# A change to a kernel

A Trainium2 kernel in Tile. Each change is traced through the code before it is run; then its result is given, and at the end why.

## The inputs

From the reference program:

~~~python
D_MODEL = 2048
BATCH = 1
SEQ = 256
DEPTH = 1
LRU_WIDTH = D_MODEL
LRU_HEADS = 16
LRU_HEAD_DIM = LRU_WIDTH // LRU_HEADS
CONV_W = 4
LRU_C = 8.0
HEAD_DIM = 128
N_Q_HEADS = 16
N_KV_HEADS = 4
GQA_GROUP = N_Q_HEADS // N_KV_HEADS
WINDOW = 128
ATTN_WIDTH = N_Q_HEADS * HEAD_DIM
KV_WIDTH = N_KV_HEADS * HEAD_DIM
N_BRANCHES = 2
C_IN = 2 * LRU_WIDTH + ATTN_WIDTH + 2 * KV_WIDTH + N_BRANCHES * D_MODEL
SPLITS = tuple(np.cumsum([LRU_WIDTH, LRU_WIDTH, ATTN_WIDTH, KV_WIDTH, KV_WIDTH]).tolist())
FFN_HIDDEN = int(math.ceil(8 * D_MODEL / 3 / 256) * 256)
N_MOD = 6
EPS = 1e-6
kernel_name = "hybrid_rglru_swa_sink_adaln_block"
_drawn_inputs = setup_inputs
def setup_inputs(seed: int = 0) -> dict:
    key = jax.random.key(seed)
    ks = jax.random.split(key, 24)
    f32 = jnp.float32
    def nrm(k, shape, scale):
        return jax.random.normal(k, shape, f32) * scale
    a0 = jax.random.uniform(ks[11], (DEPTH, LRU_WIDTH), f32, 0.9, 0.999)
    p0 = a0 ** (1.0 / LRU_C)
    lru_lambda = jnp.log(p0) - jnp.log1p(-p0)
    return {
        "x": nrm(ks[0], (BATCH, SEQ, D_MODEL), 1.0),
        "c": nrm(ks[1], (BATCH, D_MODEL), 1.0),
        "ada_w": nrm(ks[2], (DEPTH, D_MODEL, N_MOD * D_MODEL), D_MODEL ** -0.5),
        "ada_b": nrm(ks[3], (DEPTH, N_MOD * D_MODEL), 0.01),
        "norm1_g": 1.0 + nrm(ks[4], (DEPTH, D_MODEL), 0.02),
        "w_in": nrm(ks[5], (DEPTH, D_MODEL, C_IN), D_MODEL ** -0.5),
        "b_in": nrm(ks[6], (DEPTH, C_IN), 0.01),
        "conv_w": nrm(ks[7], (DEPTH, CONV_W, LRU_WIDTH), CONV_W ** -0.5),
        "conv_b": nrm(ks[8], (DEPTH, LRU_WIDTH), 0.01),
        "lru_wa": nrm(ks[9], (DEPTH, LRU_HEADS, LRU_HEAD_DIM, LRU_HEAD_DIM), LRU_HEAD_DIM ** -0.5),
        "lru_ba": nrm(ks[10], (DEPTH, LRU_WIDTH), 0.01),
        "lru_wx": nrm(ks[12], (DEPTH, LRU_HEADS, LRU_HEAD_DIM, LRU_HEAD_DIM), LRU_HEAD_DIM ** -0.5),
        "lru_bx": nrm(ks[13], (DEPTH, LRU_WIDTH), 0.01),
        "lru_lambda": lru_lambda,
        "sinks": nrm(ks[14], (DEPTH, N_Q_HEADS), 0.5),
        "w_lru_out": nrm(ks[15], (DEPTH, LRU_WIDTH, D_MODEL), LRU_WIDTH ** -0.5),
        "w_attn_out": nrm(ks[16], (DEPTH, ATTN_WIDTH, D_MODEL), ATTN_WIDTH ** -0.5),
        "w_o": nrm(ks[17], (DEPTH, D_MODEL, D_MODEL), D_MODEL ** -0.5),
        "norm2_g": 1.0 + nrm(ks[18], (DEPTH, D_MODEL), 0.02),
        "w_ffn_in": nrm(ks[19], (DEPTH, D_MODEL, 2 * FFN_HIDDEN), D_MODEL ** -0.5),
        "w_ffn_out": nrm(ks[20], (DEPTH, FFN_HIDDEN, D_MODEL), FFN_HIDDEN ** -0.5),
        "final_g": 1.0 + nrm(ks[21], (D_MODEL,), 0.02),
    }
def setup_inputs(seed=0):
    import zlib
    import numpy as np
    out = dict(_drawn_inputs(seed))
    spreads = {}
    factors = {'ada_b': 2.782,
     'norm1_g': 4.259,
     'b_in': 4.816,
     'conv_b': 5.821,
     'lru_ba': 40.35,
     'lru_bx': 27.97,
     'sinks': 7.97,
     'norm2_g': 4.583,
     'final_g': 7.701}
    for name, (base, spread) in spreads.items():
        noise = np.random.default_rng([zlib.crc32(name.encode()), seed]).standard_normal(out[name].shape)
        drawn = base * np.exp(spread * noise) if base else spread * noise
        out[name] = __import__('jax').numpy.asarray(drawn.astype(out[name].dtype))
    for name, factor in factors.items():
        out[name] = (out[name] * factor).astype(out[name].dtype)
    return out
~~~

## The kernel

This version passes the check below. Parts that the changes do not touch are left out, as marked.

~~~python
import math
from contextlib import ExitStack
import concourse.bass as bass
import concourse.tile as tile
from concourse import mybir
from concourse.masks import make_identity
from concourse._compat import with_exitstack
F32 = mybir.dt.float32
F32R = mybir.dt.float32r
AF = mybir.ActivationFunctionType
ALU = mybir.AluOpType
AX = mybir.AxisListType
PSUM = bass.MemoryType.PSUM
P = 128
D = 2048
S = 256
NK = D // P
HID = 5632
NH = HID // P
EPS = 1e-6
NEG = -1.0e30
QK = 128 ** -0.5
CH = 1024
V_C, V_N1, V_N2 = 0, 16, 32
V_BIN = 48
V_CW = V_BIN + 88
V_CB = V_CW + 64
V_BA, V_BX, V_LAM = V_CB + 16, V_CB + 32, V_CB + 48
V_ADA = V_CB + 64
V_SINK = V_ADA + 96
NV = V_SINK + 16
SL_U, SL_LG, SL_Q, SL_K, SL_V, SL_GL, SL_GA = 0, 4, 8, 12, 13, 14, 18
ADA_L = (2, 4, 3, 5)
PIECES = ((0, 3), (3, 7), (7, 11), (11, 16))
AHEAD, N_HI, N_LO, N_ADA, N_B4 = 6, 4, 3, 3, 24
SLACK = 1.5
T_PE, T_DVE, T_ACT = 2.62 / 1024, 1.13 / 1024, 0.95 / 1024
@with_exitstack
def hybrid_layer(
    ctx: ExitStack, tc, vecs, x_t, ada_s, ada_l, w_in, bv_row, lru_w, w_lru, w_att, w_o,
    w_f1, w_f2a, w_f2b, w_f2c, fg_row, out,
):
    nc = tc.nc
    ctx.enter_context(tc.manual_schedule())
    const = ctx.enter_context(tc.tile_pool(name="const", bufs=1))
    wp = ctx.enter_context(tc.tile_pool(name="wp", bufs=1))
    hp = ctx.enter_context(tc.tile_pool(name="hp", bufs=2))
    bp = ctx.enter_context(tc.tile_pool(name="bp", bufs=N_B4))
    ap_ = ctx.enter_context(tc.tile_pool(name="ap", bufs=1))
    sp = ctx.enter_context(tc.tile_pool(name="sp", bufs=2))
    ps_w = ctx.enter_context(tc.tile_pool(name="ps_w", bufs=4, space=PSUM))
    ps_m = ctx.enter_context(tc.tile_pool(name="ps_m", bufs=4, space=PSUM))
    dp = ctx.enter_context(tc.tile_pool(name="dp", bufs=1, space=bass.MemoryType.DRAM))
    used = {"b4": 0, "m": 0}
    room = {"b4": N_B4 - 2, "m": 4}
    def free(b4=0, m=0):
        used["b4"] -= b4
        used["m"] -= m
    def b4(name, dt=F32, shape=(4, S)):
        used["b4"] += 1
        return bp.tile([P, *shape], dt, tag="b4", name=name)
    def wtile(name):
        return ps_w.tile([P, 2, S], F32, tag="w", name=name)
    def mtile(name):
        used["m"] += 1
        return ps_m.tile([P, 512], F32, tag="m", name=name)
    def f32(ap):
        return ap.bitcast(F32)
    def rows(t):
        return slice(t * P, (t + 1) * P)
    vec = const.tile([P, NV], F32, name="vec")
    nc.sync.dma_start(vec, vecs)
    def load_x(name):
        ts = []
        for q in range(4):
            t = b4(f"{name}{q}")
            nc.sync.dma_start(t, x_t[:, 4 * q:4 * q + 4, :])
            ts.append(t)
        return ts
    xT = load_x("xT")
    cact = const.tile([P, NK], F32, name="cact")
    nc.scalar.activation(cact, vec[:, V_C:V_C + NK], AF.Silu)
    ident = const.tile([P, P], F32, name="ident")
    make_identity(nc, ident)
    ones = const.tile([P, P], F32, name="ones")
    nc.vector.memset(ones, 1.0)
    mask = const.tile([P, 256], F32, name="mask")
# ... lines 88 to 92 left out
    nc.gpsimd.affine_select(
        out=mask[:, P:256], in_=mask[:, P:256], compare_op=ALU.is_ge, fill=NEG, base=0,
        pattern=[[-1, P]], channel_multiplier=1,
    )
    eps_t = const.tile([P, 1], F32, name="eps_t")
    nc.vector.memset(eps_t, EPS)
    clock = {"pe": 0.0, "dve": 0.0, "act": 0.0}
    def charge(dve=0.0, act=0.0):
        clock["dve"] = max(clock["dve"], clock["pe"]) + dve
        clock["act"] = max(clock["act"], clock["pe"]) + act
    posts = []
    sides = []
    def run_posts():
        for g in list(posts):
            try:
                charge(*next(g))
            except StopIteration:
                posts.remove(g)
    class Side:
        def __init__(self, gen, most=1):
            self.gen, self.most = gen, most
            self.cost = next(gen)
        def fits(self):
            c = self.cost
            return all(n == 0 or used[k] + n <= room[k] for k, n in zip(("b4", "m"), c[2:4])) and (len(c) < 5 or c[4]())
        def advance(self):
            if self.cost is None or not self.fits():
                return False
            charge(*self.cost[:2])
            self.cost = next(self.gen, None)
            return True
        def finish(self):
            while self.advance():
                pass
            assert self.cost is None
    def run_sides(end):
        for s in sides:
            for _ in range(s.most):
                if s.cost is None:
                    break
                if (
                    max(clock["dve"], clock["pe"]) + s.cost[0] > end + SLACK
                    or max(clock["act"], clock["pe"]) + s.cost[1] > end + SLACK
                    or not s.advance()
                ):
                    break
    items = []
    live = {}
    at = {"load": 0, "hi": 0, "lo": 0}
    def do_load(i):
        src, cols = items[i][0], items[i][1]
        raw = wp.tile([P, CH], F32, tag="raw", name=f"raw{i}", bufs=AHEAD - 1)
        nc.sync.dma_start(raw[:, :cols], src)
        live[i] = [raw, None, None]
    def do_hi(i):
        cols, keep = items[i][1], items[i][4]
        if keep:
            hi = b4(f"hi{i}", F32R, (CH,))
        else:
            hi = wp.tile([P, CH], F32R, tag="hi", name=f"hi{i}", bufs=N_HI)
        nc.scalar.copy(hi[:, :cols], live[i][0][:, :cols])
        charge(0, cols * T_ACT)
        live[i][1] = hi
    def do_lo(i):
        cols, keep = items[i][1], items[i][4]
        if keep:
            lo = b4(f"lo{i}", F32R, (CH,))
        else:
            lo = wp.tile([P, CH], F32R, tag="lo", name=f"lo{i}", bufs=N_LO)
        raw, hi = live[i][0], live[i][1]
        nc.vector.tensor_tensor(lo[:, :cols], raw[:, :cols], f32(hi[:, :cols]), op=ALU.subtract)
        charge(cols * T_DVE, 0)
        live[i][2] = lo
        live[i][0] = None
    def upto(what, fn, n):
        while at[what] < min(n, len(items)):
            fn(at[what])
            at[what] += 1
    def step(i):
        _, cols, mm, post, _, weight = items[i]
        end = clock["pe"] + cols * T_PE * weight
        run_posts()
        upto("load", do_load, i + AHEAD)
        upto("hi", do_hi, i + N_HI)
        upto("lo", do_lo, i + N_LO)
        _, hi, lo = live.pop(i)
        mm(hi, lo)
        run_sides(end)
        clock["pe"] = end
        if post is not None:
            posts.append(post())
    def mm3(ps, l, r, start, stop):
        (lh, ll), (rh, rl) = l, r
        nc.tensor.matmul(ps, lhsT=lh, rhs=rh, start=start, stop=False, skip_group_check=True)
        nc.tensor.matmul(ps, lhsT=lh, rhs=rl, start=False, stop=False, skip_group_check=True)
        nc.tensor.matmul(ps, lhsT=ll, rhs=rh, start=False, stop=stop, skip_group_check=True)
    def add_slab(slab, name, act, k0, k1, post, in_rows=False, before=None):
        banks = []
        def products(a, b):
            def go(hi, lo):
                if a == k0:
                    if before is not None:
                        before()
                    banks.extend(wtile(f"{name}_{k0}_{i}") for i in range(2))
                for kt in range(a, b):
                    first, last = kt == k0, kt == k1 - 1
                    ah, al = act(kt)
                    c0 = (kt - a) * 512
                    if in_rows:
                        w = (hi[:, c0:c0 + 512], lo[:, c0:c0 + 512])
                        for t in range(2):
                            mm3(
                                banks[t].rearrange("p j n -> p (j n)"), (ah[:, rows(t)], al[:, rows(t)]), w, first, last
                            )
                    else:
                        for f in range(4):
                            cs = slice(c0 + f * P, c0 + (f + 1) * P)
                            mm3(
                                banks[f // 2][:, f % 2, :], (hi[:, cs], lo[:, cs]), (ah, al), first and f % 2 == 0, last
                            )
            return go
        for a in range(k0, k1, 2):
            b = min(a + 2, k1)
            items.append((
                slab[:, a * 512:b * 512], (b - a) * 512, products(a, b), (lambda: post(banks)) if b == k1 else None,
                False, 1,
            ))
    modc = const.tile([P, 6, NK], F32, name="modc")
    def add_bias(m, cols, n, k0):
        dst = modc[:, m, k0:k0 + n]
        vb = V_ADA + m * NK + k0
        nc.vector.tensor_tensor(dst, cols, vec[:, vb:vb + n], op=ALU.add)
        if m in (1, 4):
            g = (V_N1 if m == 1 else V_N2) + k0
            nc.vector.scalar_tensor_tensor(dst, dst, 1.0, vec[:, g:g + n], op0=ALU.add, op1=ALU.mult)
    def col_sums(pa, n, name):
        cols = mtile(name)
        for f in range(n):
            nc.tensor.matmul(
                cols[:, f:f + 1], lhsT=pa[:, f * P:(f + 1) * P], rhs=ones[:, 0:1],
                start=f == 0, stop=True, skip_group_check=True,
            )
        return cols
    def ada_dot(src, w, name, bufs=N_ADA, tags=("araw",) * N_ADA):
        n = NK * w // CH
        src = src.rearrange("(c p n) -> c p n", p=P, n=CH)
        got = []
        def fetch(c):
            tag = tags[c % bufs]
            raw = wp.tile([P, CH], F32, tag=tag, name=f"{name}_{c}", bufs=N_ADA if tag == "araw" else AHEAD - 1)
            nc.sync.dma_start(raw, src[c])
            got.append(raw)
        yield 0, 0
        for c in range(bufs - 1):
            fetch(c)
        yield CH * T_DVE, 0
        pa = ap_.tile([P, 2048], F32, tag="pal", name=name)[:, :w]
        for c in range(n):
            if c + bufs - 1 < n:
                fetch(c + bufs - 1)
            raw, c0 = got[c], 0
            while c0 < CH:
                kt, w0 = divmod(c * CH + c0, w)
                m = min(CH - c0, w - w0)
                r, p = raw[:, c0:c0 + m], pa[:, w0:w0 + m]
                if kt == 0:
                    nc.vector.tensor_scalar(p, r, cact[:, 0:1], None, op0=ALU.mult)
                else:
                    nc.vector.scalar_tensor_tensor(p, r, cact[:, kt:kt + 1], p, op0=ALU.mult, op1=ALU.add)
                c0 += m
            got[c] = None
            if c < n - 1:
                yield CH * T_DVE, 0
        yield 0, 0, 0, 1
        return pa
    h_hi = hp.tile([P, NK, S], F32R, tag="h", name="h_hi")
    h_lo = hp.tile([P, NK, S], F32R, tag="h", name="h_lo")
    hact = lambda kt: (h_hi[:, kt, :], h_lo[:, kt, :])
    normed = {}
    def x_norm(q, rx):
        nc.vector.tensor_tensor(xT[q], xT[q], rx.unsqueeze(1).broadcast_to([P, 4, S]), op=ALU.mult)
        normed[q] = True
    FIRST = N_ADA + AHEAD - 1, ("raw",) * (AHEAD - 1) + ("araw",) * N_ADA
    def ada_start(i):
        k0, k1 = PIECES[i]
        n = k1 - k0
        pa = yield from ada_dot(ada_s[k0 * 2 * P * D:k1 * 2 * P * D], 2 * n * P, f"as{i}", *(FIRST if i == 0 else ()))
        cols = col_sums(pa, 2 * n, f"mc{i}")
        qs = [q for q in range(k0 // 4, (k1 - 1) // 4 + 1) if q not in normed]
        yield 0.2 + 1.13 * len(qs), 0
        add_bias(1, cols[:, 0:n], n, k0)
        add_bias(0, cols[:, n:2 * n], n, k0)
        free(m=1)
        for q in qs:
            x_norm(q, rx)
        for k in range(k0, k1, 2):
            yield 0, 0.7 * min(2, k1 - k)
            ts_ = []
            for kt in range(k, min(k + 2, k1)):
                tj = sp.tile([P, S], F32, tag="t2", name=f"hx{kt}")
                nc.scalar.activation(
                    tj, xT[kt // 4][:, kt % 4, :], AF.Identity,
                    bias=modc[:, 0, kt:kt + 1], scale=modc[:, 1, kt:kt + 1],
                )
                nc.scalar.copy(h_hi[:, kt, :], tj)
                ts_.append((kt, tj))
            yield 0.33 * len(ts_), 0
            for kt, tj in ts_:
                nc.vector.tensor_tensor(h_lo[:, kt, :], tj, f32(h_hi[:, kt, :]), op=ALU.subtract)
    START = [s + g for g in range(4) for s in (SL_U, SL_LG)] + [SL_K, SL_V] + list(range(SL_Q, SL_Q + 4))
    ready = set()
    acc = {}
    def start_post(i, s):
        def post(banks):
            if i == 0:
                acc[s] = b4(f"acc{s}")
            a = acc[s]
            if i > 0:
                for b in range(2):
                    a2 = a[:, 2 * b:2 * b + 2, :]
                    nc.vector.tensor_tensor(a2, banks[b], a2, op=ALU.add)
                yield 1.2, 0
            elif s == SL_V:
                for b in range(2):
                    nc.vector.tensor_tensor(
                        a[:, 2 * b:2 * b + 2, :], banks[b], bvb.rearrange("p (j n) -> p j n", n=S), op=ALU.add
                    )
                yield 1.2, 0
            else:
                for f in range(4):
                    v = V_BIN + 4 * s + f
                    nc.scalar.activation(a[:, f, :], banks[f // 2][:, f % 2, :], AF.Identity, bias=vec[:, v:v + 1])
                yield 0, 1.6
            if i == 0 and s == SL_V:
                free(b4=1)
            if i == len(PIECES) - 1:
                ready.add(s)
        return post
    start_sides = {}
    def piece_ready(i):
        def before():
            start_sides[i].finish()
            sides[:] = [s for s in sides if s is not start_sides[i]]
            if i + 1 < len(PIECES):
                start_sides[i + 1] = Side(ada_start(i + 1), 2)
                sides.insert(0, start_sides[i + 1])
            else:
                free(b4=4)
                sides.extend([*mix, ada_mid])
        return before
# ... lines 343 to 349 left out
    def ada_vec(m):
        pa = yield from ada_dot(ada_l[ADA_L.index(m)], D, f"al{m}")
        if m != 5:
            cols = col_sums(pa, NK, f"mcl{m}")
            yield 0.2, 0
            add_bias(m, cols[:, 0:NK], NK, 0)
            free(m=1)
            return
        for c in range(4):
            if c:
                yield 0.8, 0
            dgs = []
            for j in range(4):
                b = V_ADA + m * NK + 4 * c + j
                dg = sp.tile([P, P], F32, tag="dg", name=f"dg{c}{j}", bufs=4)
                nc.vector.tensor_scalar(dg, ident, vec[:, b:b + 1], None, op0=ALU.mult)
                dgs.append(dg)
            yield 0, 0, 0, 1
            pb = mtile(f"pb{c}")
            cs = slice(c * 512, (c + 1) * 512)
            nc.tensor.matmul(pb, lhsT=ones, rhs=pa[:, cs], start=True, stop=False, skip_group_check=True)
            for j in range(4):
                nc.tensor.matmul(
                    pb[:, j * P:(j + 1) * P], lhsT=ones, rhs=dgs[j], start=False, stop=True, skip_group_check=True
                )
            yield 0, 0.55
            nc.scalar.copy(pa[:, cs], pb)
            free(m=1)
        bcs[m] = pa
    def chain(ms):
        for m in ms:
            yield from ada_vec(m)
    nsp = const.tile([P, NK], F32, name="nsp")
    psp = const.tile([P, NK], F32, name="psp")
    def decay():
        lam = vec[:, V_LAM:V_LAM + NK]
        e_ = sp.tile([P, NK], F32, tag="sm", name="e_")
        z_ = sp.tile([P, NK], F32, tag="sm2", name="z_")
        w_ = sp.tile([P, NK], F32, tag="sm3", name="w_")
        yield 0.2, 0
        nc.vector.tensor_scalar(e_, lam, -1.0, None, op0=ALU.mult)
        nc.vector.tensor_tensor(z_, e_, lam, op=ALU.max)
        yield 0, 1.5
        nc.scalar.activation(z_, z_, AF.Exp, scale=-1.0)
        yield 1, 0
        nc.vector.tensor_scalar(w_, z_, 2.0, None, op0=ALU.add)
        nc.vector.reciprocal(w_, w_)
        nc.vector.tensor_tensor(z_, z_, w_, op=ALU.mult)
        nc.vector.tensor_tensor(w_, z_, z_, op=ALU.mult)
        nc.vector.memset(nsp, 1.0 / 19.0)
        for n in (17, 15, 13, 11, 9, 7, 5, 3, 1):
            if n in (15, 9, 3):
                yield 1, 0
            nc.vector.tensor_tensor(nsp, nsp, w_, op=ALU.mult)
            nc.vector.tensor_scalar(nsp, nsp, 1.0 / n, None, op0=ALU.add)
        yield 1, 0
        nc.vector.tensor_tensor(nsp, nsp, z_, op=ALU.mult)
        nc.vector.tensor_scalar(e_, e_, 0.0, None, op0=ALU.max)
        nc.vector.scalar_tensor_tensor(psp, nsp, 2.0, e_, op0=ALU.mult, op1=ALU.add)
        nc.vector.tensor_scalar(nsp, psp, -8.0, None, op0=ALU.mult)
        nc.vector.tensor_scalar(psp, psp, 8.0, None, op0=ALU.mult)
    y_hi, y_lo = {}, {}
    def lru(g):
        yield 0, 0, 4, 0, lambda: {SL_U + g, SL_LG + g, "decay"} <= ready
        u, gate = acc[SL_U + g], acc[SL_LG + g]
        lw = b4(f"lw{g}", F32, (2, 4, P))
        uc, r, ig = b4(f"uc{g}"), b4(f"r{g}"), b4(f"ig{g}")
        nc.sync.dma_start(lw, lru_w[g])
        for j in range(4):
            if j % 2 == 0:
                yield 2.4, 0
            h = 4 * g + j
            cw = lambda k: vec[:, V_CW + 16 * k + h:V_CW + 16 * k + h + 1]
            nc.vector.tensor_scalar(
                uc[:, j, :], u[:, j, :], cw(3), vec[:, V_CB + h:V_CB + h + 1], op0=ALU.mult, op1=ALU.add
            )
            for k in range(3):
                d = 3 - k
                nc.vector.scalar_tensor_tensor(
                    uc[:, j, d:], u[:, j, :S - d], cw(k), uc[:, j, d:], op0=ALU.mult, op1=ALU.add
                )
        waiting = []
        def sigmoids():
            for ps, dst, i, vb in waiting:
                for j in range(2):
                    h = 4 * g + 2 * i + j
                    nc.scalar.activation(dst[:, 2 * i + j, :], ps[:, j, :], AF.Sigmoid, bias=vec[:, vb + h:vb + h + 1])
            waiting.clear()
            free(m=2)
        for i in range(2):
# ... lines 440 to 442 left out
            for w, dst, vb in ((0, r, V_BA), (1, ig, V_BX)):
                ps = mtile(f"lr{g}{w}{i}").rearrange("p (j n) -> p j n", n=S)
                for j in range(2):
# ... lines 446 to 448 left out
                    )
                waiting.append((ps, dst, i, vb))
        free(b4=1)
        yield 0, 1.4
# ... lines 453 to 463 left out
        yield 1.13, 0
        nc.vector.scalar_tensor_tensor(b2, b2, 1.0, r, op0=ALU.add, op1=ALU.mult)
        yield 0, 2.3
        nc.scalar.activation(b2, b2, AF.Sqrt)
# ... lines 468 to 471 left out
        for j in range(4):
            nc.vector.tensor_tensor_scan(uc[:, j, :], a[:, j, :], ig[:, j, :], 0.0, op0=ALU.mult, op1=ALU.add)
        nc.vector.tensor_tensor(uc, uc, gate, op=ALU.mult)
        free(b4=5)
# ... lines 476 to 478 left out
        yield 1.13, 0
        nc.vector.tensor_tensor(yl, uc, f32(yh), op=ALU.subtract)
        free(b4=1)
        y_hi[g], y_lo[g] = yh, yl
    at_hi, at_lo = {}, {}
    def attention(g):
        yield 0, 0, 3, 0, lambda: {SL_Q + g, SL_K, SL_V} <= ready
        qT, kT = acc[SL_Q + g], acc[SL_K]
        vt = acc[SL_V].rearrange("p (t a) n -> p t (a n)", t=2)
        oh, ol = b4(f"oh{g}", F32R), b4(f"ol{g}", F32R)
        sink = vec[:, V_SINK + 4 * g:V_SINK + 4 * g + 4]
        for blk in range(2):
            nkeys = P * (blk + 1)
# ... lines 492 to 495 left out
            for i in range(4 // per):
                ps = mtile(f"s{g}{blk}{i}").rearrange("p (j n) -> p j n", n=nkeys)
                for j in range(per):
                    nc.tensor.matmul(
                        ps[:, j, :], lhsT=qT[:, i * per + j, blk * P:(blk + 1) * P], rhs=kT[:, g, :nkeys],
                        start=j == 0, stop=True, skip_group_check=True,
                    )
                pss.append(ps)
            yield 0.6 * (blk + 1), 0
            if blk == 1:
# ... lines 506 to 508 left out
            for i, ps in enumerate(pss):
                nc.vector.scalar_tensor_tensor(
                    sc[:, i * per:(i + 1) * per, :], ps, QK, mk.unsqueeze(1).broadcast_to([P, per, nkeys]),
                    op0=ALU.mult, op1=ALU.add,
                )
            mx = sp.tile([P, 4], F32, tag="mx", name=f"mx{g}{blk}")
            nm = sp.tile([P, 4], F32, tag="nm", name=f"nm{g}{blk}")
            den = sp.tile([P, 4], F32, tag="den", name=f"den{g}{blk}")
            es = sp.tile([P, 4], F32, tag="es", name=f"es{g}{blk}")
# ... lines 518 to 526 left out
            yield 0.8 + 0.3 * blk, 0
            nc.vector.tensor_tensor(den, den, es, op=ALU.add)
            nc.vector.reciprocal(den, den)
            for j in range(4):
                nc.vector.tensor_scalar(sc[:, j, :], sc[:, j, :], den[:, j:j + 1], None, op0=ALU.mult)
            yield 0, 0, 0, blk + 1
            pts, pTs = [], []
            for kb in range(blk + 1):
                pt = mtile(f"pt{g}{blk}{kb}")
                for j in range(4):
                    nc.tensor.transpose(pt[:, j * P:(j + 1) * P], sc[:, j, kb * P:(kb + 1) * P], ident)
                pts.append(pt)
            yield 0, 0.55 * (blk + 1)
            for kb in range(blk + 1):
                pT = sp.tile([P, 512], F32, tag="t2", name=f"pT{g}{blk}{kb}")
                nc.scalar.copy(pT, pts[kb])
                pTs.append(pT)
            free(m=blk + 1)
            yield 0, 0, 0, 1
# ... lines 546 to 551 left out
            nc.scalar.copy(oh[:, :, dst], pov)
            yield 0.6, 0
            nc.vector.tensor_tensor(ol[:, :, dst], pov, f32(oh[:, :, dst]), op=ALU.subtract)
            free(m=1)
        free(b4=2)
        at_hi[g], at_lo[g] = oh, ol
    def mixers(gs):
        if gs[0] == 0:
            yield from decay()
            ready.add("decay")
        for g in gs:
            yield from lru(g)
        for g in gs:
            yield from attention(g)
    gl, ga, m_hi, m_lo = {}, {}, {}, {}
    def gate_post(s, i, to):
        def post(banks):
            dst = b4(f"gate{s}")
            for f in range(4):
                b = V_BIN + 4 * s + f
                nc.scalar.activation(dst[:, f, :], banks[f // 2][:, f % 2, :], AF.Sigmoid, bias=vec[:, b:b + 1])
            to[i] = dst
            yield 0, 1.8
        return post
    def lru_post(s):
        def post(banks):
            if s == 3:
                free(b4=8)
            for i in range(2):
                a2 = gl[s][:, 2 * i:2 * i + 2, :]
                nc.vector.tensor_tensor(a2, banks[i], a2, op=ALU.mult)
            yield 1.2, 0
        return post
    def att_post(s):
        def post(banks):
            for i in range(2):
                a2 = ga[s][:, 2 * i:2 * i + 2, :]
                nc.vector.tensor_tensor(a2, banks[i], a2, op=ALU.mult)
            yield 1.2, 0
            nc.vector.tensor_tensor(ga[s], ga[s], gl[s], op=ALU.add)
            yield 1.13, 0
            mh = b4(f"mh{s}", F32R)
            nc.scalar.copy(mh, ga[s])
            yield 0, 0.95
            ml = b4(f"ml{s}", F32R)
            nc.vector.tensor_tensor(ml, ga[s], f32(mh), op=ALU.subtract)
            m_hi[s], m_lo[s] = mh, ml
            free(b4=2)
            yield 1.13, 0
        return post
    def force(g):
        return mix[g % 2].advance() or mix[1 - g % 2].advance()
    def of(his, los, until=None):
        def act(kt):
            g = kt // 4
            while until is not None and g not in los:
                assert until(g), (used, [x.cost for x in mix])
            while until is None and g not in los:
                run_posts()
            return his[kt // 4][:, kt % 4, :], los[kt // 4][:, kt % 4, :]
        return act
    for i in range(4):
        add_slab(w_in[SL_GL + i], f"wgl{i}", hact, 0, NK, gate_post(SL_GL + i, i, gl))
    yact = of(y_hi, y_lo, lambda g: force(g))
    aact = of(at_hi, at_lo, lambda g: force(g))
    for s in range(4):
        add_slab(w_lru[s], f"wl{s}", yact, 0, NK, lru_post(s))
# ... lines 619 to 622 left out
    x1d = dp.tile([S, D], F32, name="x1d")
    x1T, second = [], {}
    def o_post(s):
        def post(banks):
            if s == 0:
                x1T.extend(load_x("x1T"))
                second["fs"] = b4("fs2")
            if s == 3:
                second["banks"] = banks
                return
            yield 0, 0
            for f in range(4):
                xf = x1T[s][:, f, :]
                nc.vector.scalar_tensor_tensor(
                    xf, banks[f // 2][:, f % 2, :], modc[:, 2, 4 * s + f:4 * s + f + 1], xf,
                    op0=ALU.mult, op1=ALU.add,
                )
            yield 1.3, 0
            sq = b4(f"sq{s}")
            nc.scalar.activation(sq, x1T[s], AF.Square)
            yield 0, 0.95
            nc.vector.tensor_reduce(second["fs"][:, s, :], sq.rearrange("p k s -> p s k"), axis=AX.X, op=ALU.add)
            yield 1.14, 0
        return post
    mact = of(m_hi, m_lo)
    def x_first():
        ada_mid.finish()
    for s in range(4):
        add_slab(w_o[s], f"wo{s}", mact, 0, NK, o_post(s), before=x_first if s == 3 else None)
    def rows_of(s, t):
        pt = mtile(f"ptx{s}{t}")
        for j in range(4):
            nc.tensor.transpose(pt[:, j * P:(j + 1) * P], x1T[s][:, j, rows(t)], ident)
        return pt
    def rows_out(s, t, pt):
        xr = b4(f"xr{s}{t}", F32, (512,))
        nc.scalar.copy(xr, pt)
        nc.sync.dma_start(x1d[rows(t), s * 512:(s + 1) * 512], xr)
        free(b4=1, m=1)
    h2 = {}
    def second_norm():
        sides[:] = [ada_ffn]
        run_posts()
        while posts:
            run_posts()
        banks, fs = second["banks"], second["fs"]
        hh = h2["hi"] = hp.tile([P, NK, S], F32R, tag="h", name="h2_hi")
        hl = h2["lo"] = hp.tile([P, NK, S], F32R, tag="h", name="h2_lo")
        ps = mtile("r2_ps")[:, 0:S]
        pts = [rows_of(0, 0)]
        for s in range(3):
            nc.tensor.matmul(ps, lhsT=ones, rhs=fs[:, s, :], start=s == 0, stop=False, skip_group_check=True)
        sq = b4("sq3")
        for f in range(4):
            xf = x1T[3][:, f, :]
            nc.vector.scalar_tensor_tensor(
                xf, banks[f // 2][:, f % 2, :], modc[:, 2, 12 + f:13 + f], xf, op0=ALU.mult, op1=ALU.add
            )
            nc.scalar.activation(sq[:, f, :], xf, AF.Square)
        pts.append(rows_of(0, 1))
        for f in range(4):
            nc.tensor.matmul(ps, lhsT=ones, rhs=sq[:, f, :], start=False, stop=f == 3, skip_group_check=True)
        r2 = b4("r2")[:, 0, :]
        nc.scalar.activation(r2, ps, AF.Sqrt, bias=eps_t, scale=1.0 / D)
        nc.vector.reciprocal(r2, r2)
        free(m=1)
        for t in range(2):
            rows_out(0, t, pts[t])
        todo = [(s, t) for s in range(1, 4) for t in range(2)]
        def h2_pair(k):
            for kt in (k, k + 1):
                xk = x1T[kt // 4][:, kt % 4, :]
                sh = modc[:, 3, kt:kt + 1]
                tj = sp.tile([P, S], F32, tag="t2", name=f"h2x{kt}")
                nc.vector.scalar_tensor_tensor(tj, xk, modc[:, 4, kt:kt + 1], r2, op0=ALU.mult, op1=ALU.mult)
                nc.scalar.activation(hh[:, kt, :], tj, AF.Identity, bias=sh)
                nc.vector.scalar_tensor_tensor(
                    hl[:, kt, :], tj, sh, f32(hh[:, kt, :]), op0=ALU.add, op1=ALU.subtract
                )
        def rest():
            for k in range(4, NK, 2):
                h2_pair(k)
                if todo:
                    st = todo.pop(0)
                    rows_out(*st, rows_of(*st))
                yield 1.33, 1.4
        for st in todo[:2]:
            rows_out(*st, rows_of(*st))
        del todo[:2]
        h2_pair(0)
        h2_pair(2)
        charge(2.7, 2)
        posts.append(rest())
    h2act = lambda kt: (h2["hi"][:, kt, :], h2["lo"][:, kt, :])
    f_hi, f_lo, silu = {}, {}, {}
    def gate_f_post(s):
        def post(banks):
            sg = silu[s] = b4(f"sg{s}")
            for i in range(2):
                nc.scalar.activation(sg[:, 2 * i:2 * i + 2, :], banks[i], AF.Silu)
            yield 0, 1.1
        return post
    def up_f_post(s):
        def post(banks):
            sg = silu.pop(s)
            for i in range(2):
                a2 = sg[:, 2 * i:2 * i + 2, :]
                nc.vector.tensor_tensor(a2, banks[i], a2, op=ALU.mult)
            yield 1.2, 0
            fh = b4(f"fh{s}", F32R)
            nc.scalar.copy(fh, sg)
            yield 0, 0.95
            fl = b4(f"fl{s}", F32R)
            nc.vector.tensor_tensor(fl, sg, f32(fh), op=ALU.subtract)
            f_hi[s], f_lo[s] = fh, fl
            yield 1.13, 0
# ... lines 739 to 744 left out
    def last_first():
        ada_ffn.finish()
        x2 = fin["x2"] = hp.tile([P, 2, D], F32, tag="h", name="x2")
        fin["fg"] = hp.tile([P, D], F32, tag="h", name="fgb")
        fin["ss"] = const.tile([P, 2, 4], F32, name="ss3")
        for n in range(3):
            for t in range(2):
                pool, tag = ((ps_w, "w"), (ps_m, "m"))[n // 2]
                fin[t, n] = pool.tile([P, 512], F32, tag=tag, name=f"pf{t}{n}")
    def fetch_last():
        yield 0, 0
        nc.sync.dma_start(fin["fg"], fg_row.partition_broadcast(P))
        for t in range(2):
            yield 0, 0
            nc.sync.dma_start(fin["x2"][:, t, :], x1d[rows(t), :])
    def out_products(jobs, t2=(0, 1), hold=None, after=None):
        def go(hi, lo):
            if hold is not None:
                hold.extend((hi, lo, j) for j in jobs)
# ... lines 764 to 781 left out
    def residual(t, n):
        x2, ds_ = fin["x2"][:, t, n * 512:(n + 1) * 512], slice(n * 512, (n + 1) * 512)
        y = sp.tile([P, 512], F32, tag="t2", name=f"y{t}{n}")
        nc.vector.tensor_tensor(y, fin[t, n], bcs[5][:, ds_], op=ALU.mult)
        nc.vector.tensor_tensor(x2, y, x2, op=ALU.add)
        yield
        nc.scalar.activation(y, x2, AF.Square, accum_out=fin["ss"][:, t, n:n + 1])
    def first_blocks():
        for n in range(3):
            for t in range(2):
                g = residual(t, n)
                next(g)
                yield 1.2, 0
                next(g, None)
                yield 0, 0.7
        for t in range(2):
            x2 = fin["x2"][:, t, :3 * 512]
            nc.vector.tensor_tensor(x2, x2, fin["fg"][:, :3 * 512], op=ALU.mult)
            yield 1.7, 0
    for kt in range(0, NH, 2):
        for i in range(2):
            items.append((w_f2a[kt + i], CH, out_products([(kt + i, 0, 0), (kt + i, 1, 512)]), None, False, 1))
        items.append((
            w_f2b[kt // 2], CH, out_products([(kt, 2, 0), (kt + 1, 2, 512)]),
            first_blocks if kt == NH - 2 else None, False, 1,
        ))
    N_HOLD = 4
    held = []
    def finish(t):
        for _ in residual(t, 3):
            pass
        st = sp.tile([P, 1], F32, tag="st", name=f"st3{t}")
        nc.vector.tensor_reduce(st, fin["ss"][:, t, :], axis=AX.X, op=ALU.add)
        r = sp.tile([P, 1], F32, tag="r3", name=f"r3{t}")
        nc.scalar.activation(r, st, AF.Sqrt, bias=eps_t, scale=1.0 / D)
        nc.vector.reciprocal(r, r)
        x2, fg, o = fin["x2"][:, t, :], fin["fg"], out[rows(t), :]
        nc.scalar.activation(x2[:, :1024], x2[:, :1024], AF.Copy, scale=r)
        nc.sync.dma_start(o[:, :1024], x2[:, :1024])
        nc.vector.scalar_tensor_tensor(x2[:, 1536:], x2[:, 1536:], r, fg[:, 1536:], op0=ALU.mult, op1=ALU.mult)
        nc.vector.tensor_scalar(x2[:, 1024:1536], x2[:, 1024:1536], r, None, op0=ALU.mult)
        nc.sync.dma_start(o[:, 1024:], x2[:, 1024:])
    def last_rows():
        for hi, lo, j in held:
            out_products([j], (1,))(hi, lo)
    for kt in range(0, NH, 2):
        late = kt >= NH - 2 * N_HOLD
        items.append((
            w_f2c[kt // 2], CH,
            out_products(
                [(kt, 3, 0), (kt + 1, 3, 512)], (0,) if late else (0, 1), held if late else None,
                last_rows if kt == NH - 2 else None,
            ),
            None, late, 0.5 if late else 1,
        ))
    mix = [Side(mixers((0, 2))), Side(mixers((1, 3)))]
    ada_mid, ada_ffn = Side(chain((2, 4, 3)), 2), Side(chain((5,)))
    bvb = b4("bvb", F32, (512,))
    first = Side(ada_start(0))
    def stages(n):
        for _ in range(n):
            first.advance()
    stages(4)
    sqx = []
    for q in range(4):
        sq = b4(f"sqx{q}")
        nc.scalar.activation(sq, xT[q], AF.Square)
        sqx.append(sq)
    rx_ps = mtile("rx_ps")[:, 0:S]
    for kt in range(NK):
        nc.tensor.matmul(rx_ps, lhsT=ones, rhs=sqx[kt // 4][:, kt % 4, :], start=kt == 0, stop=kt == NK - 1)
    rx = const.tile([P, S], F32, name="rx")
    nc.scalar.activation(rx, rx_ps, AF.Sqrt, bias=eps_t, scale=1.0 / D)
    free(b4=4, m=1)
    stages(5)
    nc.vector.reciprocal(rx, rx)
    x_norm(0, rx)
    stages(3)
    upto("load", do_load, AHEAD - 1)
    nc.sync.dma_start(bvb, bv_row.partition_broadcast(P))
    upto("hi", do_hi, N_HI - 1)
    first.finish()
    start_sides[0] = first
    clock.update(pe=0.0, dve=0.0, act=0.0)
    for i in range(len(items)):
        step(i)
    finish(0)
    finish(1)
def _layout(i):
    import numpy as np
    f = lambda n: np.asarray(i[n])
    col = lambda v: v.reshape(-1, P).T
    def slabs(w):
        n = w.shape[1] // 512
        return w.reshape(NK, P, n, 512).transpose(2, 1, 0, 3).reshape(n, P, NK * 512)
    def pairs(w):
        return w.reshape(NH // 2, 2, P, 512).transpose(0, 2, 1, 3).reshape(NH // 2, P, CH)
    ada_w, ada_b = f("ada_w")[0], f("ada_b")[0]
    vecs = np.concatenate(
# ... lines 881 to 886 left out
    def loads(w):
        return w.reshape(NK, P, -1).transpose(1, 0, 2).reshape(P, -1, CH).transpose(1, 0, 2).ravel()
    start = [loads(ada_w.reshape(D, 6, NK, P)[:, [1, 0], k0:k1].reshape(D, -1)) for k0, k1 in PIECES]
    later = np.stack([loads(ada_w[:, m * D:(m + 1) * D]) for m in ADA_L])
    lru = np.stack([f("lru_wa")[0], f("lru_wx")[0]]).reshape(2, 4, 4, P, P).transpose(1, 3, 0, 2, 4)
    w2 = f("w_ffn_out")[0]
    made = {
# ... lines 894 to 901 left out
def kernel(**inputs):
# ... lines 903 to 906 left out
    for name, a in _layout(inputs).items():
        arrays[f"in_{name}_dram"] = a
        args.append(
            nc.dram_tensor(f"in_{name}_dram", a.shape, mybir.dt.from_np(a.dtype), kind="ExternalInput").ap()
        )
    args.append(nc.dram_tensor("out_dram", (S, D), F32, kind="ExternalOutput").ap())
# ... lines 913 to 917 left out
~~~

## The check

Each version is built for the chip and then run in the instruction-level simulator with its race detector on. The run must end, and the outputs must be finite and agree with the reference within bounds. A version can fail by a data race, a semaphore race, a deadlock, NaN or inf, wrong values, a read of memory that it has not written, or a refusal by the build. The simulator fills memory that was never written with NaN and refuses most reads of bytes that still belong to an earlier tile. Tile gives a tile its slot at its first write; tiles of one tag take their slots in the order in which the code first writes them, while other ready work may be reordered; a deadlock over slots is found when the kernel is built. The race detector takes semaphore waits and drains, with what follows from them, as order. Queue order serves between TensorE's matmuls and transposes, except in the row-tile case below; on another engine it does not order a compute instruction's write after an earlier compute instruction's read, whatever the distance. It also counts as data races, when nothing orders them, two engines on one PSUM bank and 32-partition quadrant, reads included; two matmuls from different row tiles of one tiling mode into one bank and quadrant; and two Pool instructions in which different Q7 cores both read or both write the same 16 partitions, the cores being counted from each operand's start partition. A wait on an engine's compute instruction covers its earlier compute instructions. Most reads of SBUF or PSUM bytes last written under another tensor's name are refused, padding included.

## Change 1, to the kernel above

~~~diff
--- before.py
+++ after.py
@@ -34,7 +34,7 @@
 PIECES = ((0, 3), (3, 7), (7, 11), (11, 16))
 AHEAD, N_HI, N_LO, N_ADA, N_B4 = 6, 4, 3, 3, 24
 SLACK = 1.5
-T_PE, T_DVE, T_ACT = 2.62 / 1024, 1.13 / 1024, 0.95 / 1024
+T_PE, T_DVE, T_ACT, T_DMA = 2.62 / 1024, 1.13 / 1024, 0.95 / 1024, 1.46 / 1024
 @with_exitstack
 def hybrid_layer(
     ctx: ExitStack, tc, vecs, x_t, ada_s, ada_l, w_in, bv_row, lru_w, w_lru, w_att, w_o,
@@ -96,10 +96,13 @@
     )
     eps_t = const.tile([P, 1], F32, name="eps_t")
     nc.vector.memset(eps_t, EPS)
-    clock = {"pe": 0.0, "dve": 0.0, "act": 0.0}
+    clock = {"pe": 0.0, "dve": 0.0, "act": 0.0, "dma": 0.0}
     def charge(dve=0.0, act=0.0):
         clock["dve"] = max(clock["dve"], clock["pe"]) + dve
         clock["act"] = max(clock["act"], clock["pe"]) + act
+    def load_time(cols):
+        clock["dma"] = max(clock["dma"], clock["pe"]) + cols * T_DMA
+        return clock["dma"] + 2
     posts = []
     sides = []
     def run_posts():
@@ -115,26 +118,26 @@
         def fits(self):
             c = self.cost
             return all(n == 0 or used[k] + n <= room[k] for k, n in zip(("b4", "m"), c[2:4])) and (len(c) < 5 or c[4]())
-        def advance(self):
-            if self.cost is None or not self.fits():
+        def advance(self, force=False):
+            if self.cost is None or not (force or self.fits()):
                 return False
             charge(*self.cost[:2])
             self.cost = next(self.gen, None)
             return True
         def finish(self):
-            while self.advance():
-                pass
-            assert self.cost is None
+            while self.cost is not None:
+                if not self.advance():
+                    clock["pe"] += 1
     def run_sides(end):
         for s in sides:
             for _ in range(s.most):
                 if s.cost is None:
                     break
-                if (
-                    max(clock["dve"], clock["pe"]) + s.cost[0] > end + SLACK
-                    or max(clock["act"], clock["pe"]) + s.cost[1] > end + SLACK
-                    or not s.advance()
-                ):
+                if max(clock["dve"], clock["pe"]) + s.cost[0] > end + SLACK:
+                    if s.fits():
+                        return
+                    break
+                if max(clock["act"], clock["pe"]) + s.cost[1] > end + SLACK or not s.advance():
                     break
     items = []
     live = {}
@@ -143,7 +146,7 @@
         src, cols = items[i][0], items[i][1]
         raw = wp.tile([P, CH], F32, tag="raw", name=f"raw{i}", bufs=AHEAD - 1)
         nc.sync.dma_start(raw[:, :cols], src)
-        live[i] = [raw, None, None]
+        live[i] = [raw, None, None, load_time(cols)]
     def do_hi(i):
         cols, keep = items[i][1], items[i][4]
         if keep:
@@ -151,8 +154,9 @@
         else:
             hi = wp.tile([P, CH], F32R, tag="hi", name=f"hi{i}", bufs=N_HI)
         nc.scalar.copy(hi[:, :cols], live[i][0][:, :cols])
+        clock["act"] = max(clock["act"], live[i][3])
         charge(0, cols * T_ACT)
-        live[i][1] = hi
+        live[i][1], live[i][3] = hi, clock["act"]
     def do_lo(i):
         cols, keep = items[i][1], items[i][4]
         if keep:
@@ -161,8 +165,9 @@
             lo = wp.tile([P, CH], F32R, tag="lo", name=f"lo{i}", bufs=N_LO)
         raw, hi = live[i][0], live[i][1]
         nc.vector.tensor_tensor(lo[:, :cols], raw[:, :cols], f32(hi[:, :cols]), op=ALU.subtract)
+        clock["dve"] = max(clock["dve"], live[i][3])
         charge(cols * T_DVE, 0)
-        live[i][2] = lo
+        live[i][2], live[i][3] = lo, clock["dve"]
         live[i][0] = None
     def upto(what, fn, n):
         while at[what] < min(n, len(items)):
@@ -170,12 +175,13 @@
             at[what] += 1
     def step(i):
         _, cols, mm, post, _, weight = items[i]
-        end = clock["pe"] + cols * T_PE * weight
         run_posts()
         upto("load", do_load, i + AHEAD)
         upto("hi", do_hi, i + N_HI)
         upto("lo", do_lo, i + N_LO)
-        _, hi, lo = live.pop(i)
+        _, hi, lo, t = live.pop(i)
+        clock["pe"] = max(clock["pe"], t)
+        end = clock["pe"] + cols * T_PE * weight
         mm(hi, lo)
         run_sides(end)
         clock["pe"] = end
@@ -241,16 +247,18 @@
             tag = tags[c % bufs]
             raw = wp.tile([P, CH], F32, tag=tag, name=f"{name}_{c}", bufs=N_ADA if tag == "araw" else AHEAD - 1)
             nc.sync.dma_start(raw, src[c])
-            got.append(raw)
+            got.append((raw, load_time(CH)))
+        def there(c):
+            return lambda: got[c][1] < clock["pe"] + 1.5
         yield 0, 0
         for c in range(bufs - 1):
             fetch(c)
-        yield CH * T_DVE, 0
+        yield CH * T_DVE, 0, 0, 0, there(0)
         pa = ap_.tile([P, 2048], F32, tag="pal", name=name)[:, :w]
         for c in range(n):
             if c + bufs - 1 < n:
                 fetch(c + bufs - 1)
-            raw, c0 = got[c], 0
+            raw, c0 = got[c][0], 0
             while c0 < CH:
                 kt, w0 = divmod(c * CH + c0, w)
                 m = min(CH - c0, w - w0)
@@ -262,7 +270,7 @@
                 c0 += m
             got[c] = None
             if c < n - 1:
-                yield CH * T_DVE, 0
+                yield CH * T_DVE, 0, 0, 0, there(c + 1)
         yield 0, 0, 0, 1
         return pa
     h_hi = hp.tile([P, NK, S], F32R, tag="h", name="h_hi")
@@ -381,7 +389,7 @@
             yield from ada_vec(m)
     nsp = const.tile([P, NK], F32, name="nsp")
     psp = const.tile([P, NK], F32, name="psp")
-    def decay():
+    def decay(_):
         lam = vec[:, V_LAM:V_LAM + NK]
         e_ = sp.tile([P, NK], F32, tag="sm", name="e_")
         z_ = sp.tile([P, NK], F32, tag="sm2", name="z_")
@@ -408,6 +416,7 @@
         nc.vector.scalar_tensor_tensor(psp, nsp, 2.0, e_, op0=ALU.mult, op1=ALU.add)
         nc.vector.tensor_scalar(nsp, psp, -8.0, None, op0=ALU.mult)
         nc.vector.tensor_scalar(psp, psp, 8.0, None, op0=ALU.mult)
+        ready.add("decay")
     y_hi, y_lo = {}, {}
     def lru(g):
         yield 0, 0, 4, 0, lambda: {SL_U + g, SL_LG + g, "decay"} <= ready
@@ -482,7 +491,7 @@
         y_hi[g], y_lo[g] = yh, yl
     at_hi, at_lo = {}, {}
     def attention(g):
-        yield 0, 0, 3, 0, lambda: {SL_Q + g, SL_K, SL_V} <= ready
+        yield 0, 0, 3, 0, lambda: len(y_hi) == 4
         qT, kT = acc[SL_Q + g], acc[SL_K]
         vt = acc[SL_V].rearrange("p (t a) n -> p t (a n)", t=2)
         oh, ol = b4(f"oh{g}", F32R), b4(f"ol{g}", F32R)
@@ -555,14 +564,9 @@
             free(m=1)
         free(b4=2)
         at_hi[g], at_lo[g] = oh, ol
-    def mixers(gs):
-        if gs[0] == 0:
-            yield from decay()
-            ready.add("decay")
-        for g in gs:
-            yield from lru(g)
-        for g in gs:
-            yield from attention(g)
+    def mixers(todo):
+        for f, g in todo:
+            yield from f(g)
     gl, ga, m_hi, m_lo = {}, {}, {}, {}
     def gate_post(s, i, to):
         def post(banks):
@@ -600,7 +604,7 @@
             yield 1.13, 0
         return post
     def force(g):
-        return mix[g % 2].advance() or mix[1 - g % 2].advance()
+        return any([m.advance() for m in mix])
     def of(his, los, until=None):
         def act(kt):
             g = kt // 4
@@ -669,9 +673,9 @@
         hh = h2["hi"] = hp.tile([P, NK, S], F32R, tag="h", name="h2_hi")
         hl = h2["lo"] = hp.tile([P, NK, S], F32R, tag="h", name="h2_lo")
         ps = mtile("r2_ps")[:, 0:S]
-        pts = [rows_of(0, 0)]
         for s in range(3):
             nc.tensor.matmul(ps, lhsT=ones, rhs=fs[:, s, :], start=s == 0, stop=False, skip_group_check=True)
+        pts = [rows_of(0, 0), rows_of(0, 1)]
         sq = b4("sq3")
         for f in range(4):
             xf = x1T[3][:, f, :]
@@ -679,7 +683,6 @@
                 xf, banks[f // 2][:, f % 2, :], modc[:, 2, 12 + f:13 + f], xf, op0=ALU.mult, op1=ALU.add
             )
             nc.scalar.activation(sq[:, f, :], xf, AF.Square)
-        pts.append(rows_of(0, 1))
         for f in range(4):
             nc.tensor.matmul(ps, lhsT=ones, rhs=sq[:, f, :], start=False, stop=f == 3, skip_group_check=True)
         r2 = b4("r2")[:, 0, :]
@@ -688,30 +691,39 @@
         free(m=1)
         for t in range(2):
             rows_out(0, t, pts[t])
-        todo = [(s, t) for s in range(1, 4) for t in range(2)]
-        def h2_pair(k):
-            for kt in (k, k + 1):
+        for t in range(2):
+            rows_out(1, t, rows_of(1, t))
+        def scaled(p):
+            for kt in (2 * p, 2 * p + 1):
                 xk = x1T[kt // 4][:, kt % 4, :]
-                sh = modc[:, 3, kt:kt + 1]
-                tj = sp.tile([P, S], F32, tag="t2", name=f"h2x{kt}")
-                nc.vector.scalar_tensor_tensor(tj, xk, modc[:, 4, kt:kt + 1], r2, op0=ALU.mult, op1=ALU.mult)
-                nc.scalar.activation(hh[:, kt, :], tj, AF.Identity, bias=sh)
+                nc.vector.scalar_tensor_tensor(xk, xk, modc[:, 4, kt:kt + 1], r2, op0=ALU.mult, op1=ALU.mult)
+        def high(p):
+            for kt in (2 * p, 2 * p + 1):
+                nc.scalar.activation(
+                    hh[:, kt, :], x1T[kt // 4][:, kt % 4, :], AF.Identity, bias=modc[:, 3, kt:kt + 1]
+                )
+        def low(p):
+            for kt in (2 * p, 2 * p + 1):
                 nc.vector.scalar_tensor_tensor(
-                    hl[:, kt, :], tj, sh, f32(hh[:, kt, :]), op0=ALU.add, op1=ALU.subtract
+                    hl[:, kt, :], x1T[kt // 4][:, kt % 4, :], modc[:, 3, kt:kt + 1], f32(hh[:, kt, :]),
+                    op0=ALU.add, op1=ALU.subtract,
                 )
         def rest():
-            for k in range(4, NK, 2):
-                h2_pair(k)
-                if todo:
-                    st = todo.pop(0)
-                    rows_out(*st, rows_of(*st))
+            pts = []
+            for p in range(NK // 2):
+                if p < 4:
+                    rows_out(2 + p // 2, p % 2, rows_of(2 + p // 2, p % 2))
+                for stage, ahead in ((low, 1), (scaled, 3), (high, 2)):
+                    if p + ahead < NK // 2:
+                        stage(p + ahead)
                 yield 1.33, 1.4
-        for st in todo[:2]:
-            rows_out(*st, rows_of(*st))
-        del todo[:2]
-        h2_pair(0)
-        h2_pair(2)
-        charge(2.7, 2)
+        scaled(0)
+        high(0)
+        low(0)
+        scaled(1)
+        high(1)
+        scaled(2)
+        charge(3.5, 1.6)
         posts.append(rest())
     h2act = lambda kt: (h2["hi"][:, kt, :], h2["lo"][:, kt, :])
     f_hi, f_lo, silu = {}, {}, {}
@@ -834,13 +846,14 @@
             ),
             None, late, 0.5 if late else 1,
         ))
-    mix = [Side(mixers((0, 2))), Side(mixers((1, 3)))]
+    todo = iter([(decay, 0)] + [(f, g) for f in (lru, attention) for g in range(4)])
+    mix = [Side(mixers(todo)) for _ in range(2)]
     ada_mid, ada_ffn = Side(chain((2, 4, 3)), 2), Side(chain((5,)))
     bvb = b4("bvb", F32, (512,))
     first = Side(ada_start(0))
     def stages(n):
         for _ in range(n):
-            first.advance()
+            first.advance(True)
     stages(4)
     sqx = []
     for q in range(4):
@@ -860,7 +873,7 @@
     upto("load", do_load, AHEAD - 1)
     nc.sync.dma_start(bvb, bv_row.partition_broadcast(P))
     upto("hi", do_hi, N_HI - 1)
-    first.finish()
+    stages(50)
     start_sides[0] = first
     clock.update(pe=0.0, dve=0.0, act=0.0)
     for i in range(len(items)):
~~~

### Trace

1. Hunks in diff order:
 - `T_DMA`, `clock["dma"]`, `load_time`: Python numbers only.
 - `advance(force)`, `finish`, `run_sides`: when generators are resumed, hence program order.
 - `do_load`/`do_hi`/`do_lo`/`step`: a fourth entry in `live[i]`.
 - `ada_dot`: `got` holds pairs; predicate `there`. Tags araw, raw.
 - `decay(_)`, `mixers(todo)`, `attention` predicate, `force`: order of mixer work; b4 and m slots, `acc`, `y_hi`.
 - `second_norm`: transposes moved, `scaled` writes `x1T` in place, `high`/`low` read it; t2 no longer used there.
 - Start-up: shared iterator `todo`, `advance(True)`, `stages(50)`.

2. Fourth entry. `live[i] = [raw, None, None, load_time(cols)]`, and `_, hi, lo, t = live.pop(i)` unpacks four. `live[i][0] = None` still drops raw. Loads in step i reach item i+5; with 5 raw slots that load takes item i's slot, whose `lo` was emitted in step i-2. No tile order changes here.

3. `there` indices. Piece 0: w = 768, n = 16*768/1024 = 12, bufs = 8, so 7 chunks are fetched before `there(0)`. At c=0, chunk 7 is fetched and `there(1)` is tested; at c=10, `there(11)` finds got[11]. With bufs=3, c=0 has chunks 0 to 2. Can `got[c+1]` be None? `got[c] = None` clears only the consumed chunk.

4. `finish` loops until cost is None. Can it spin for ever? Time predicates become true because `clock["pe"] += 1`. The other condition is m: `yield 0, 0, 0, 1` needs used m at most 3. Before pieces 1 to 3 the mixers have not joined `sides`. At `x_first` the attention outputs have already been consumed, so their m tiles are returned; ffn likewise follows `rest`'s balanced rows. It ends each time. `clock["pe"] = end` then rewinds the number, which alters only pacing.

5. Start-up. `stages(4)`, 5, 3, 50 total 62. Piece 0 has 1+12+1+1+4 = 19 yields, so it is exhausted, and further calls return False at `self.cost is None`. After 9 stages only products have run; `x_norm(0, rx)` still precedes `qs` work, since the 12 chunks and m yield come first. Forced skipping of `fits` meets m use 0 after `free(b4=4, m=1)`.

6. Shared iterator. Construction: mix[0] takes decay, mix[1] takes lru 0. `ready.add("decay")` sits after psp's last write, and lru tests for it. Then lru 1, 2, 3 and attention 0..3 go to whichever generator is free. No pair is taken twice.

7. Does the weaker `lambda: len(y_hi) == 4` let attention read `acc[SL_K]`, `acc[SL_V]`, `acc[SL_Q+g]` before the last piece is added? START order is U/LG pairs, K, V, Q0..Q3. Piece 3 has 3 items per slab. Let t=0 be LG3's last item: `ready` follows at t=2; K at 5, V at 8, Q0 at 11, Q1 at 14, Q2 at 17, Q3 at 20. lru has seven printed yields, one per item, so counts alone would permit about t=8 before the left-out yields. The DVE clock is tighter: a slab is 2560 columns, 6.55 us of PE, less 2.83 for `lo` and 1.2 for the sum, leaving about 2.5. All 14 slabs offer near 35 us. Decay charges 5.2, and each lru 7.06 in printed charges, plus the charges in left-out lines, those of the scans and gate multiply among them (about 3.4 or more). That is about 47 us or more before `y_hi` reaches 4. Lru 3 also waits for a free generator. So Q3's sum precedes attention by a margin, though by pacing rather than by a test; DMA stalls in the model could shrink it. Weights need 1.46 per 2.62 us, so stalls are small.

8. Can `assert until(g)` fail, or b4 overflow? After piece 3 used b4 is 14. Two lrus bring 22, equal to room. Gates add one per 21 us unchecked: 23, 24 at worst over 42 us, with lrus finishing meanwhile. At the first w_lru item, 14+4 = 18, one lru makes 22 and fits; attention cannot hold slots then, as all four y come first. Attention at 18: 21, back to 19; next 22, back to 20; the third is refused at 23 until `free(b4=8)`, which runs before w_att needs it as far as the printed lines show (lines 619 to 622 are left out). m: one lru or attention needs at most 2, plus 1 held by ada_mid, within 4. The list in `any([...])` resumes both sides, which is harmless.

9. `second_norm` PSUM. `ps`, two transposes: three of four m slots. `rows_of(1,0)` takes the fourth; `rows_of(1,1)` reuses the slot of `ps`, whose Sqrt reader is already queued, or a copied one. `ps` accumulation is split by transposes into other banks; the group's flags touch only its own bank. No circular wait.

10. In-place scaling against the transposes feeding x1d. `scaled(p)` writes `x1T[p//2]`. Before rest: scaled 0,1 (x1T[0]) and 2 (x1T[1]) come after all `rows_of(0,*)`, `rows_of(1,*)`. In rest: p=0 emits rows_of(2,0), scaled(3); p=1 rows_of(2,1), then scaled(4) on x1T[2]; p=3 rows_of(3,1), then scaled(6) on x1T[3]. Each raw read is traced first, and Tile orders the later write behind it. Square of x1T[3] is earlier too. All eight x1d blocks are written.

11. Are hh/hl written before the matmuls read them? Before rest: high 0,1, low 0. Item 0 reads pair 0. Step 1 runs p=0: low(1), scaled(3), high(2); item 1 reads pair 1. Middle, step 4: p=3 gives low(4), with high(4) from p=2. Last, step 7: p=6 gives low(7), with high(7) from p=5 and scaled(7) from p=4. Exactly in time, given that the call is in the first item; that add_slab line is in the left-out part.

12. Operands: the in-place `scalar_tensor_tensor` has identical input and output patterns in SBUF, with [P,1] scalars; hh and hl are written as before. `tj + sh - hh` is the same arithmetic. r2 stays live to scaled(7) with b4 use near 18 or below.

13. Weighing: no certain fault. The riskiest read is attention's read of K/V/Q sums, ordered by DVE budget and START order; next is low(p+1), closed by `for stage, ahead in ((low, 1), (scaled, 3), (high, 2))` and `run_posts()` at each step's head. The forecast is a pass, with doubt left on the pacing.

Verdict before the run: it passes the check (chance of passing: 83 in 100).

### Result

The version passed the check.

## Why change 1 passed

A near version deadlocked:

~~~text
DeadlockException: Deadlock detected!
Tile as0_8_187 (needed by I-188, InstDMACopy from kernel.py::249) is waiting for a slot of tag 'raw' of pool 'wp' (bufs=5); all of that tag's slots are held by raw0_165, raw1_167, raw2_169, raw3_171, raw4_173.
If the tiles on a line above must be live at the same time, raise bufs= for their tag or give some of them another tag.
  line 926, in kernel: with tile.TileContext(nc) as tc:
~~~

From that version to this one:

~~~diff
--- before.py
+++ after.py
@@ -119,6 +119,6 @@
             c = self.cost
             return all(n == 0 or used[k] + n <= room[k] for k, n in zip(("b4", "m"), c[2:4])) and (len(c) < 5 or c[4]())
-        def advance(self):
-            if self.cost is None or not self.fits():
+        def advance(self, force=False):
+            if self.cost is None or not (force or self.fits()):
                 return False
             charge(*self.cost[:2])
@@ -854,5 +854,5 @@
     def stages(n):
         for _ in range(n):
-            first.advance()
+            first.advance(True)
     stages(4)
     sqx = []
@@ -874,5 +874,5 @@
     nc.sync.dma_start(bvb, bv_row.partition_broadcast(P))
     upto("hi", do_hi, N_HI - 1)
-    first.finish()
+    stages(50)
     start_sides[0] = first
     clock.update(pe=0.0, dve=0.0, act=0.0)
~~~

The riskiest place is the start-up. Change 1 adds `there(c)`, the test `got[c][1] < clock["pe"] + 1.5`. There `clock["pe"]` is still 0, and the first load is booked at 1.46 + 2 = 3.46, so the test fails.

In the near version `stages` therefore got one step, which fetched chunks 0 to 6. `there(0)` then refused the other 11 calls. `upto("load", do_load, AHEAD - 1)` put `raw0` to `raw4` next on tag `raw`. Only later did `first.finish()` advance `clock["pe"]` and fetch `as0_8`, whose tag `tags[8 % 8]` is `raw`. The message names that tile and those five holders. They are released by `do_lo`, emitted only in `step`, after the product of `as0_8` on the Vector queue: a cycle.

`first.advance(True)` skips the test. The twelve forced stages before the weight loads fetch chunks 0 to 11 and consume 0 to 10. Only `as0_11` may still hold a `raw` slot, and its product waits on no weight `lo`. `stages(50)` then drains the rest without `fits`.

The deciding rule, slots given in order of first writes, comes from the stated check, and the message confirms the holders. The in-place `x1T` scaling also holds: `rest` emits each `rows_of` before the `scaled` that overwrites its source.

On a chip. No chip run of this version is shown, and a pass in the simulator leaves that open.

The trace in hindsight. The forecast was right, but the trace did not address the nearest danger. Step 5 counted 19 yields and 62 stages correctly, yet of the conditions in `fits` it checked only the m count. It never asked what `there(0)` would answer at `clock["pe"]` 0, nor that `as0_8` to `as0_11` share tag `raw` with `raw0` to `raw4`.

The "emitted in step i-2" of step 2 fails for items 0 and 1, whose `lo` is emitted in step 0, for item 0 after the load of item 5, which waits for it. Steps 10 and 11 close the new `second_norm` order soundly, apart from the unseen call site. Step 7 rests on a guessed charge for left-out lines, and step 8 partly on left-out slab order. The pass settles, in the checker, the doubts of steps 7 and 8 for this build only. It does not turn the pacing into a tested condition.

To carry over. When a readiness test on a modelled clock is added to a generator that also runs before that clock advances, evaluate it there. Then check whether postponed fetches now come after other tiles of their own tag.
